# A change to a kernel

A Trainium2 kernel in Tile for eight cores. Each change is traced through the code before it is run; then its result is given, and at the end why.

## The inputs

From the reference program:

~~~python
D_MODEL = 1024
BATCH = 1
SEQ = 512
DEPTH = 1
PLE_DIM = 256
N_ATT_HEADS = 8
ATT_HEAD_DIM = 64
ATT_WIDTH = N_ATT_HEADS * ATT_HEAD_DIM
KV_RANK = 128
N_IDX_HEADS = 8
IDX_HEAD_DIM = 64
TOPK_MAX = 256
Q_BLOCK = 128
D_CONV = 512
CONV_GROUPS = 8
CONV_K = 3
D_FF = 2816
FFN_CONV_K = 3
N_BRANCHES = 2
LN_EPS = 1e-5
DEEPNORM_ALPHA = (2.0 * DEPTH) ** 0.25
DEEPNORM_BETA = (8.0 * DEPTH) ** -0.25
IN_SPLITS = (ATT_WIDTH, KV_RANK, N_IDX_HEADS * IDX_HEAD_DIM, IDX_HEAD_DIM, N_IDX_HEADS,
             D_CONV, D_CONV, D_CONV, D_MODEL, D_MODEL)
IN_WIDTH = sum(IN_SPLITS)
kernel_name = "hybrid_dsa_shortconv_convffn_deepnorm_ple"
~~~

The reference program's inputs, by name, type and shape, before any split over the cores:

~~~text
x: bfloat16 [1, 512, 1024]
p: bfloat16 [1, 1, 512, 256]
ln_emb_g: bfloat16 [1024]
ln_emb_b: bfloat16 [1024]
w_in: bfloat16 [1, 1024, 4808]
b_gate: bfloat16 [1, 2, 1024]
kv_norm_g: bfloat16 [1, 128]
w_uk: bfloat16 [1, 8, 128, 64]
w_uv: bfloat16 [1, 8, 128, 64]
k_idx_ln_g: bfloat16 [1, 64]
k_idx_ln_b: bfloat16 [1, 64]
mix_conv_w: bfloat16 [1, 3, 512]
mix_conv_b: bfloat16 [1, 512]
w_br_att: bfloat16 [1, 512, 1024]
w_br_conv: bfloat16 [1, 512, 1024]
w_o: bfloat16 [1, 1024, 1024]
ln1_g: bfloat16 [1, 1024]
ln1_b: bfloat16 [1, 1024]
w_ffn_up: bfloat16 [1, 1024, 5632]
ffn_conv_w: bfloat16 [1, 3, 5632]
ffn_conv_b: bfloat16 [1, 5632]
w_ffn_down: bfloat16 [1, 2816, 1024]
w_ple_gate: bfloat16 [1, 1024, 1024]
b_ple_gate: bfloat16 [1, 1024]
w_ple: bfloat16 [1, 256, 1024]
ln2_g: bfloat16 [1, 1024]
ln2_b: bfloat16 [1, 1024]
~~~

## The kernel

This version passes the check below. Parts that the changes do not touch are left out, as marked.

~~~python
import numpy as np
import ml_dtypes
from concourse import mybir
import concourse.bass as bass
from concourse.libnrt import PhysicalAddress
from concourse.replica_groups import get_dma_mask_from_physical, logical_to_physical_core_id
BF = mybir.dt.bfloat16
F32 = mybir.dt.float32
FH = mybir.dt.float16
ACTF = mybir.ActivationFunctionType
OP = mybir.AluOpType
AX = mybir.AxisListType
D = 1024
ALPHA = 2.0 ** 0.25
EPS = 1e-5
NEG = -1e30
RG = [list(range(8))]
def input_shard_spec():
    tok = ("core_a", "core_b", "hbm")
    return {
        "x": (None, tok, None),
        "p": (None, None, tok, None),
    }
def kernel(tc, ins, outs):
# ... lines 25 to 36 left out
    with tc.sbuf_pool(name="sb", bufs=1) as sb, tc.sbuf_pool(name="wk", bufs=2) as wk, \
            tc.psum_pool(name="ps", bufs=4) as psb, tc.psum_pool(name="pss", bufs=3) as pss, \
            tc.psum_pool(name="pst", bufs=1) as pst:
        def big(name):
            return psb.tile([128, 512], F32, name=name, tag="big")
        def small(name, shape=(128, 512), dt=F32):
            return pss.tile(list(shape), dt, name=name, tag="small")
        def tpt(name, shape, dt=BF):
            return pst.tile(list(shape), dt, name=name, tag="tp")
        def ld(o, i):
            return sp.dma_start(out=o, in_=i)
        H0 = sb.tile([128, 8, 512], FH, name="H0")
        KK = sb.tile([128, 8, 128], FH, name="KK")
        CC = sb.tile([128, 8, 64], FH, name="CC")
        GA = sb.tile([128, 8, 2, 64], BF, name="GA")
        CY = sb.tile([64, 8, 64], BF, name="CY")
        QL = sb.tile([128, 8, 64], FH, name="QL")
        H1 = [sb.tile([128, 8, w], BF, name=f"H1{j}") for j, w in enumerate((128, 128, 256))]
        H1k = lambda k: H1[min(k // 2, 2)][:, :, 64 * (k - 2 * min(k // 2, 2)):64 * (k - 2 * min(k // 2, 2)) + 64]
        EP = ((0, 2), (2, 5), (5, 8))
        E = [sb.tile([128, 8, 64 * (z - a)], BF, name=f"E{j}") for j, (a, z) in enumerate(EP)]
        OG = [sb.tile([64, 8, w], BF, name=f"OG{j}") for j, w in enumerate((256,) * 4)]
        with tc.collective(replica_groups=RG,
                           shared_outs=[t[:] for t in (H0, KK, CC, QL, GA, CY, *H1, *E, *OG)], sems=16) as cc, \
                tc.manual_schedule():
            sems = list(cc.sems)
            def gather(dst, src):
                s = sems.pop(0)
                inc = cc.remote_dma_broadcast_einops(dst[:], src, remote_sem=s, repeat="R p f -> S p R f")
                cc.wait_inc(s, inc, acquire=[dst[:]])
            def a2a(dst, src):
                s = sems.pop(0)
                inc = cc.remote_dma_broadcast_einops(dst, src, remote_sem=s, rearrange="R P S F -> S P R F")
                cc.wait_inc(s, inc, acquire=[dst])
            idf = sb.tile([128, 256], F32, name="idf")
            dve.memset(idf[:], 0.0)
            ib = sb.tile([128, 128], BF, name="ib")
# ... lines 74 to 76 left out
            wz = sb.tile([128, 512], BF, name="wz")
            dve.memset(wz[:], 0.0)
            half = sb.tile([128, 2], F32, name="half")
            dve.memset(half[:, 0:1], -0.5)
            dve.memset(half[:, 1:2], 0.5)
            def power(o, i, n, e):
                pool.tensor_tensor(out=o, in0=i, in1=half[0:n, e:e + 1], op=OP.pow)
            r8 = lambda v: v.rearrange("(k p) -> k p", p=128)
            row = lambda v: v.rearrange("(o d) -> o d", o=1)
            x_sb = sb.tile([64, D], BF, name="x_sb")
            ld(x_sb[:], ins["x"][0])
            PRa = sb.tile([16, 128], BF, name="PRa")
            act.dma_start(out=PRa[0:8, :], in_=r8(ins["ln_emb_g"][:]))
            ld(PRa[8:16, :], r8(ins["ln_emb_b"][:]))
            gbr = sb.tile([2, D], BF, name="gbr", tag="T5")
            wkq = sb.tile([128, 8, 712], BF, name="wkq", tag="WA")
            w_in = ins["w_in"][0].rearrange("(k p) c -> p k c", p=128)
            ld(wkq[:, :, 640:712], w_in[:, :, 1152:1224])
            ld(gbr[0:1, :], row(ins["ln_emb_g"][:]))
            ld(gbr[1:2, :], row(ins["ln_emb_b"][:]))
            PRb = sb.tile([32, 128], BF, name="PRb")
            dve.memset(PRb[:], 0.0)
# ... lines 99 to 101 left out
            for j in range(2):
                ld(wkq[:, 4 * j:4 * j + 4, 128:640], w_in[:, 4 * j:4 * j + 4, 640:1152])
            ld(wkq[:, :, 0:128], w_in[:, :, 512:640])
            mk_sb = sb.tile([128, 256], BF, name="mk_sb")
            ld(mk_sb[:], c_mk[bass.ds(pid, 1)].rearrange("o p s -> (o p) s"))
            warm = sb.tile([128, 1], F32, name="warm")
            dve.memset(warm[:], 0.0)
            act.activation(out=warm[:], in_=warm[:], func=ACTF.Tanh)
            r8x32 = lambda v: v.rearrange("p (r u) -> p r u", r=8)
            par = lambda v, h: v.rearrange("p (r a u) -> p a r u", r=8, a=2)[:, h]
            def keep_warm(n, alloc):
                d = alloc("wm") if n else None
                for _ in range(n):
                    pe.matmul(d[:], wz[:, 0:128], wz[:], start=True, stop=True)
            tpw = lambda name: tpt(name, [128, 512], F32)
            keep_warm(4, big)
            onec = sb.tile([128, 2], BF, name="onec")
            dve.memset(onec[:, 0:1], 1.0 / 1024.0)
            dve.memset(onec[:, 1:2], -1.0 / 1024.0)
            oner = sb.tile([1, 64], BF, name="oner")
            dve.memset(oner[:], 1.0)
            onef = sb.tile([64, 128], F32, name="onef")
            dve.memset(onef[:], 1.0)
            DL = sb.tile([65, 2, 64], FH, name="DL")
            dve.memset(DL[64:65, 0, :], 0.0)
            dve.memset(DL[64:65, 1, :], 1.0)
            INF = 3.0e38
            srt = sb.tile([128, 129], F32, name="srt")
            mn = sb.tile([128, 130], F32, name="mn")
            dve.memset(mn[:, 128:130], NEG * 0.1)
            fone = sb.tile([128, 1], BF, name="fone")
            dve.memset(fone[:], 1.0)
            dve.memset(srt[:, 0:1], INF)
            PQ = sb.tile([64, 128], BF, name="PQ")
            dve.memset(PQ[:], 0.0)
            PF = sb.tile([32, 352], BF, name="PF")
            dve.memset(PF[:], 0.0)
            qh = sb.tile([128, 4, 128], BF, name="qh")
            ql = sb.tile([128, 4, 128], BF, name="ql")
            dve.memset(qh[:], 0.0)
            dve.memset(ql[:], 0.0)
            mark = sb.tile([1, 4], BF, name="mark")
            cu = wk.tile([64, 514], FH, name="cu", tag="gu")
            pool.memset(cu[:, 0:2], 0.0)
            idh = sb.tile([128, 128], FH, name="idh")
            I2 = sb.tile([128, 64], BF, name="I2")
            dup = sb.tile([128, 2, 128], BF, name="dup")
# ... lines 149 to 152 left out
            st = sb.tile([64, 2, 6], F32, name="st")
# ... lines 154 to 160 left out
            PV = sb.tile([128, 16], F32, name="PV")
            act.copy(PV[:], tp[:])
            GBc = sb.tile([128, 8, 2], BF, name="GBc")
            act.copy(GBc[:], PV[:].rearrange("p (a k) -> p k a", a=2))
            xg = sb.tile([128, 8, 64], F32, name="xg", tag="T1")
            xh = sb.tile([128, 8, 64], BF, name="xh", tag="LNb")
            xl = sb.tile([128, 8, 64], BF, name="xl", tag="LNs")
# ... lines 168 to 170 left out
            mv = sb.tile([64, 2], F32, name="mv")
            dve.bn_aggr(out=mv[:], in_=st[:].rearrange("p a b -> p (a b)"))
            S2 = sb.tile([64, 2], F32, name="S2")
            v2 = sb.tile([64, 1], F32, name="v2")
            rs0 = sb.tile([64, 1], F32, name="rs0")
# ... lines 176 to 179 left out
            for j in range(2):
                dve.tensor_tensor(out=xl[:, K4[j]], in0=xg[:, K4[j]], in1=xh[:, K4[j]], op=OP.subtract)
            keep_warm(3, big)
            GB = sb.tile([2, 72], F32, name="GB")
            pgk = big("pgk")
# ... lines 185 to 191 left out
            R2 = sb.tile([2, 64], F32, name="R2")
            R2b = sb.tile([2, 2, 64], BF, name="R2b")
# ... lines 194 to 201 left out
            dgr = sb.tile([64, 64], F32, name="dgr")
            dve.tensor_scalar(out=dgr[:], in0=idf[0:64, 0:64], scalar1=rs0[:], scalar2=None, op0=OP.mult)
            mvv = sb.tile([64, 2], F32, name="mvv")
            st2 = sb.tile([64, 6], F32, name="st2")
            dve.bn_stats(out=st2[:], in_=pk[:, 0:64])
            wc = sb.tile([64, 8], F32, name="wc")
# ... lines 208 to 210 left out
            rs2 = sb.tile([64, 1], F32, name="rs2")
# ... lines 212 to 218 left out
            PVb = sb.tile([128, 32], F32, name="PVb")
            act.copy(PVb[:], tpb[:])
            col = lambda c: PVb[:, c:c + 1]
            rv = sb.tile([64, 1], F32, name="rv")
# ... lines 223 to 228 left out
            h0y = sb.tile([128, 8, 64], F32, name="h0y", tag="T2")
            h0f = sb.tile([128, 8, 64], F32, name="h0f", tag="HF")
            h0T = sb.tile([128, 8, 64], FH, name="h0T")
            yh = sb.tile([128, 8, 64], BF, name="yh")
            yl = sb.tile([128, 8, 64], BF, name="yl", tag="T3")
# ... lines 234 to 236 left out
            kn = sb.tile([64, 2, 64], F32, name="kn")
# ... lines 238 to 240 left out
            def q_mm(q, t, ks):
                for k in ks:
                    pe.matmul(pqs[t // 2][:, t % 2, :], wkq[:, k, 128 + 128 * t:256 + 128 * t], (yh, yl)[q][:, k, :],
                              start=(q + t % 2 + k == 0), stop=(q == 1 and t % 2 == 1 and k == 7))
            def q_evac(j):
                s2 = slice(2 * j, 2 * j + 2)
                for h in range(2):
                    a, z = 64 * h, 64 * h + 64
                    act.copy(qh[a:z, s2, a:z], pqs[j][a:z])
                for h in range(2):
                    a, z = 64 * h, 64 * h + 64
                    dve.tensor_tensor(out=ql[a:z, s2, a:z], in0=pqs[j][a:z], in1=qh[a:z, s2, a:z], op=OP.subtract)
            def yl_part(j):
                dve.tensor_tensor(out=yl[:, K4[j]], in0=h0y[:, K4[j]], in1=yh[:, K4[j]], op=OP.subtract)
# ... lines 255 to 262 left out
            kc = sb.tile([128, 2, 64], FH, name="kc")
            kf = sb.tile([128, 64], F32, name="kf")
# ... lines 265 to 270 left out
            RSb = sb.tile([128, 64], F32, name="RSb")
            act.copy(RSb[:], prb[:, 0:64])
            rsw = sb.tile([128, 1], F32, name="rsw")
            act.activation(out=rsw[:], in_=prb[:, 64:65], func=ACTF.Copy, scale=float(8 ** -0.5 * 64 ** -0.5))
            wsel = sb.tile([128, 4], F32, name="wsel")
            dve.tensor_scalar(out=wsel[0:64, :], in0=wc[:].rearrange("p (a b) -> p a b", b=2)[:, :, 0],
                              scalar1=rsw[0:64], scalar2=None, op0=OP.mult)
            dve.tensor_scalar(out=wsel[64:128, :], in0=prb[64:128, 72:80].rearrange("p (a b) -> p a b", b=2)[:, :, 1],
                              scalar1=rsw[64:128], scalar2=None, op0=OP.mult)
            for j in range(2):
                dve.tensor_tensor(out=h0f[:, K4[j]], in0=h0y[:, K4[j]], in1=RSb[:].unsqueeze(1).to_broadcast([128, 4, 64]), op=OP.mult)
                act.copy(h0T[:, K4[j]], h0f[:, K4[j]])
            gather(H0, h0T[:].rearrange("p k t -> p (k t)"))
            for j in range(2):
                for t in (2 * j, 2 * j + 1):
                    q_mm(0, t, range(4, 8))
                for t in (2 * j, 2 * j + 1):
                    q_mm(1, t, range(8))
                q_evac(j)
            held = [klast]
            def ldh(o, i):
                d = sp.dma_start(out=o, in_=i)
                if held:
                    tc.add_manual_dep(d.ins, held.pop().ins.name,
                                      mybir.DependencyInfo(mybir.DependencyClass.Sync, mybir.DependencyReason.DATA),
                                      reason="exchange first")
            wgt = sb.tile([128, 2, 8, 128], BF, name="wgt")
            wcx = sb.tile([128, 8, 2, 64], BF, name="wcx")
            wqb = sb.tile([128, 8, 2, 64], BF, name="wqb")
            wuk = sb.tile([128, 64], BF, name="wuk")
            wuv = sb.tile([128, 8, 64], BF, name="wuv")
            for j, c in enumerate((0, 1224)):
                ldh(wqb[:, :, j, :], w_in[:, :, bass.ds(pid * 64 + c, 64)])
            for j in range(2):
                ld(wcx[:, :, j, :], w_in[:, :, bass.ds(pid * 64 + (1736 + 512 * j), 64)])
            ld(wuk[:], ins["w_uk"][0][bass.ds(pid, 1)].rearrange("o r d -> (o r) d"))
            ld(PQ[40:42, :], ins["b_gate"][0][:, bass.ds(pid * 128, 128)])
            ld(PQ[42:45, 0:64], ins["mix_conv_w"][0][:, bass.ds(pid * 64, 64)])
            ld(PQ[45:46, 0:64], ins["mix_conv_b"][:, bass.ds(pid * 64, 64)])
            for j in range(2):
                ld(wgt[:, j], w_in[:, :, bass.ds(pid * 128 + (2760 + 1024 * j), 128)])
            for h in range(2):
                ld(PF[4 * h:4 * h + 3, :], ins["ffn_conv_w"][0][:, bass.ds(pid * 352 + 2816 * h, 352)])
                ld(PF[4 * h + 3:4 * h + 4, :], ins["ffn_conv_b"][:, bass.ds(pid * 352 + 2816 * h, 352)])
            ld(wuv[:], ins["w_uv"][0].rearrange("h r d -> r h d"))
            p_sb = sb.tile([64, 256], BF, name="p_sb")
            ld(p_sb[:], ins["p"][0, 0])
            wpl = sb.tile([128, 2, D], BF, name="wpl")
            ld(wpl[:], ins["w_ple"][0].rearrange("(k p) c -> p k c", p=128))
            Df = sb.tile([128, 4, 64], F32, name="Df")
            Dh = sb.tile([128, 4, 64], BF, name="Dh")
            Dl = sb.tile([128, 4, 64], BF, name="Dl")
            pool.tensor_tensor(out=Df[:], in0=I2[:].unsqueeze(1).to_broadcast([128, 4, 64]),
                               in1=wsel[:].unsqueeze(2).to_broadcast([128, 4, 64]), op=OP.mult)
            pool.tensor_copy(Dh[:], Df[:])
            pool.tensor_tensor(out=Dl[:], in0=Df[:], in1=Dh[:], op=OP.subtract)
            pool.tensor_copy(idh[:], idf[:, 0:128])
            for h in range(2):
                for j in range(2):
                    pool.tensor_copy(dup[:, h, 64 * j:64 * j + 64], ib[:, 64 * h:64 * h + 64])
            rh = sb.tile([128, 4, 512], BF, name="rh", tag="T5")
            rw = sb.tile([128, 4, 512], BF, name="rw", tag="T6")
            psc = small("psc", (128, 256))
            def raw(t):
                pr = big("pr")
                pe.matmul(pr[:], qh[:, t, :], kTs[0], start=True, stop=False)
                pe.matmul(pr[:], qh[:, t, :], kTs[1], start=False, stop=False)
                pe.matmul(pr[:], ql[:, t, :], kTs[0], start=False, stop=True)
                act.activation(out=rh[:, t, :], in_=pr[:], func=ACTF.Relu)
                dve.scalar_tensor_tensor(out=rw[:, t, :], in0=pr[:], scalar=0.0, in1=rh[:, t, :], op0=OP.max, op1=OP.subtract)
            def hsum(t, lo):
                for h in range(2):
                    o = r8x32(psc[64 * h:64 * h + 64, :])
                    if lo:
                        pe.matmul(o, Dh[:, t, :], par(rw[:, t, :], h), start=False, stop=(t == 3))
                    else:
                        pe.matmul(o, Dh[:, t, :], par(rh[:, t, :], h), start=False, stop=False)
                        pe.matmul(o, Dl[:, t, :], par(rh[:, t, :], h), start=False, stop=False)
            for t in range(4):
                raw(t)
            for h in range(2):
                pe.matmul(r8x32(psc[64 * h:64 * h + 64, :]), ib[:, 64 * h:64 * h + 64], r8x32(mk_sb[:]), start=True, stop=False)
            for t in range(4):
                hsum(t, 0)
                if t:
                    hsum(t - 1, 1)
            hsum(3, 1)
            pkc = tpt("pkc", [64, 128], F32)
            for k in range(8):
                pe.matmul(pkc[:], h0T[:, k, :], wkq[:, k, 0:128], start=(k == 0), stop=(k == 7))
            sqj = sb.tile([64, 128], BF, name="sqj")
            ms = sb.tile([64, 1], F32, name="ms")
            act.activation(out=sqj[:], in_=pkc[:], func=ACTF.Square, scale=128.0 ** -0.5, accum_out=ms[:])
            mse = sb.tile([64, 1], F32, name="mse")
            pool.tensor_scalar(out=mse[:], in0=ms[:], scalar1=EPS, scalar2=None, op0=OP.add)
            rc = sb.tile([64, 1], F32, name="rc")
            power(rc[:], mse[:], 64, 0)
            cn = sb.tile([64, 128], FH, name="cn")
            act.activation(out=cn[:], in_=pkc[:], func=ACTF.Copy, scale=rc[:])
            sc = sb.tile([128, 256], F32, name="sc")
            nx = [wk.tile([128, 256], F32, name="nxt") for _ in range(2)]
            def largest(r):
                dve.max(out=srt[:, 1 + 8 * r:9 + 8 * r], in_=(nx[(r + 1) % 2] if r else psc)[:])
            def strike(r):
                dve.match_replace(out=nx[r % 2][:], in_to_replace=srt[:, 1 + 8 * r:9 + 8 * r],
                                  in_values=(nx[(r + 1) % 2] if r else psc)[:], imm_value=-INF)
            NR = 11
            for r in range(NR):
                largest(r)
                if r < NR - 1:
                    strike(r)
                if r == 0:
                    act.copy(sc[:], psc[:])
            def after(i):
                held.append(pool.memset(mark[:, i:i + 1], 0.0))
            pcx, pcb = big("pcx"), big("pcb")
            for k in range(8):
                pe.matmul(pcb[:], wqb[:, k].rearrange("p a c -> p (a c)"), H0[:, :, 64 * k:64 * k + 64], start=(k == 0), stop=(k == 7))
            tpc = tpt("tpc", [128, 64], FH)
            pe.transpose(tpc[:], cn[:], idh[0:64, 0:64])
            cc_ = sb.tile([128, 64], FH, name="ccT")
            act.copy(cc_[:].rearrange("p (a u) -> p a u", a=2), tpc[:].rearrange("p (u a) -> p a u", a=2))
            gather(CC, cc_[:])
            wukT = sb.tile([64, 128], BF, name="wukT")
            tp = small("tpuk", (64, 128), BF)
            pe.transpose(tp[:], wuk[:], ib[:])
            act.copy(wukT[:], tp[:])
            qa = wk.tile([64, 512], FH, name="qa", tag="ua0")
            act.copy(qa[:], pcb[0:64, :])
            gsc = sb.tile([128, 1], F32, name="gsc")
            act.activation(out=gsc[:], in_=col(2), func=ACTF.Copy, scale=0.125)
            pql = small("pql")
            for k in range(8):
                pe.matmul(pcx[:], wcx[:, k].rearrange("p a c -> p (a c)"), H0[:, :, 64 * k:64 * k + 64],
                          start=(k == 0), stop=(k == 7))
                if k == 3:
                    pe.matmul(pql[:], wukT[:], qa[:], start=True, stop=True)
            qs = wk.tile([128, 512], FH, name="qs", tag="ua1")
            act.activation(out=qs[:], in_=pql[:], func=ACTF.Copy, scale=gsc[:])
            a2a(QL[:], qs[:].rearrange("p (s t) -> p s t", s=8))
            after(0)
            wbc = sb.tile([64, 8, D], BF, name="wbc", tag="WC")
            wbv = ins["w_br_conv"][0].rearrange("(k p) c -> p k c", p=64)
            for j in range(2):
                ldh(wbc[:, 4 * j:4 * j + 4], wbv[:, 4 * j:4 * j + 4])
            wo = sb.tile([128, 8, D], BF, name="wo")
            wov = ins["w_o"][0].rearrange("(k p) c -> p k c", p=128)
            ld(wo[:, 0:2], wov[:, 0:2])
            cvb = wk.tile([64, 512], F32, name="cvb", tag="sg")
            act.copy(cvb[:], pcb[64:128, :])
            cvc = wk.tile([64, 512], F32, name="cvc", tag="ua0")
            act.copy(cvc[:], pcx[0:64, :])
            cvx = wk.tile([64, 512], F32, name="cvx", tag="ua1")
            act.copy(cvx[:], pcx[64:128, :])
            pool.tensor_tensor(out=cu[:, 2:514], in0=cvc[:], in1=cvx[:], op=OP.mult)
            PW = sb.tile([128, 64], F32, name="PW")
            PC = sb.tile([128, 3, 32], F32, name="PC")
            tp = small("tpPQ", (128, 64), BF)
            pe.transpose(tp[:], PQ[:], ib[0:64, 0:64])
            act.copy(PW[:], tp[:])
            hb = sb.tile([128, 2], F32, name="hb")
            act.activation(out=hb[:], in_=PW[:, 40:42], func=ACTF.Copy, scale=0.5)
            dgc = sb.tile([64, 3, 64], FH, name="dgc")
            for j in range(3):
                act.activation(out=dgc[:, j, :], in_=idf[0:64, 0:64], func=ACTF.Copy, scale=PW[0:64, 42 + j:43 + j])
            gs = sb.tile([128, 8, 2, 64], BF, name="gs")
            def gate(j, ks=range(8), pg=None):
                pg = pg or small("pg")
                for k in ks:
                    pe.matmul(pg[:], wgt[:, j, k, :], H0[:, :, 64 * k:64 * k + 64], start=(k == 0), stop=(k == 7))
                return pg
            def gate_act(j, pg):
                gt = wk.tile([128, 512], BF, name="gt")
                act.activation(out=gt[:], in_=pg[:], func=ACTF.Tanh, scale=0.5, bias=hb[:, j:j + 1])
                pool.tensor_scalar(out=gs[:, :, j, :], in0=gt[:].rearrange("p (s t) -> p s t", s=8),
                                   scalar1=0.5, scalar2=0.5, op0=OP.mult, op1=OP.add)
            gate_act(0, gate(0))
            pg1 = gate(1, range(2))
            pcv = big("pcv")
            for j in range(3):
                pe.matmul(pcv[0:64, :], dgc[:, j, :], cu[:, j:j + 512], start=(j == 0), stop=(j == 2))
            ca = wk.tile([64, 512], F32, name="ca", tag="ua0")
            act.activation(out=ca[:], in_=pcv[0:64, :], func=ACTF.Identity, bias=PW[0:64, 45:46])
            cy = sb.tile([64, 512], BF, name="cy")
            pool.tensor_tensor(out=cy[:], in0=ca[:], in1=cvb[:], op=OP.mult)
            a2a(CY[:], cy[:].rearrange("p (s t) -> p s t", s=8))
            after(1)
            wba = sb.tile([128, 4, D], BF, name="wba", tag="WD")
            wav = ins["w_br_att"][0].rearrange("(k p) c -> p k c", p=128)
            for j in range(2):
                ldh(wba[:, 2 * j:2 * j + 2], wav[:, 2 * j:2 * j + 2])
            gate(1, range(2, 6), pg1)
            thr = sb.tile([128, 1], F32, name="thr")
            mb = sb.tile([128, 256], BF, name="mb")
            def threshold(lo, hi, sw):
                n = hi - lo + 1
                for h in range(2):
                    dve.tensor_copy(sw[64 * h:64 * h + 64, 0:n], srt[64 - 64 * h:128 - 64 * h, 128 - lo:(127 - hi if hi < 128 else None):-1])
                dve.tensor_tensor(out=mn[:, 129 - n:129], in0=srt[:, lo:hi + 1], in1=sw[:, 0:n], op=OP.min)
                dve.tensor_reduce(out=thr[:], in_=mn[:, 129 - n:130], axis=AX.X, op=OP.max)
            def mask():
                dve.tensor_scalar(out=mb[:], in0=sc[:], scalar1=thr[:], scalar2=NEG, op0=OP.is_lt, op1=OP.mult)
            threshold(128 - 8 * NR, 8 * NR, nx[(NR - 1) % 2])
            fl = sb.tile([128, 1], BF, name="fl")
            dve.tensor_tensor(out=fl[:], in0=srt[:, 8 * NR:8 * NR + 1], in1=thr[:], op=OP.is_gt)
            pfl = small("pfl", (1, 1))
            pe.matmul(pfl[:], fl[:], fone[:], start=True, stop=True)
            gate(1, range(6, 8), pg1)
            gate_act(1, pg1)
            a2a(GA[:].rearrange("p r j t -> p r (j t)"), gs[:].rearrange("p s j t -> p s (j t)"))
            after(2)
            for j in range(1, 4):
                ldh(wo[:, 2 * j:2 * j + 2], wov[:, 2 * j:2 * j + 2])
            mask()
            fli = sb.tile([1, 1], mybir.dt.int32, name="fli")
            dve.tensor_copy(fli[:], pfl[:])
            more = nc.values_load(fli[0:1, 0:1], engines=[mybir.EngineType.DVE], min_val=0, max_val=128)
            with tc.If(more > 0):
                strike(NR - 1)
                for r in range(NR, 16):
                    largest(r)
                    if r < 15:
                        strike(r)
                threshold(0, 128, nx[1])
                mask()
            cN = sb.tile([128, 4, 128], FH, name="cN")
            tp = small("tpcn", (128, 4, 128), FH)
            for r in range(8):
                pe.transpose(tp[64 * (r % 2):64 * (r % 2) + 64, r // 2, :], CC[:, r, :], idh[:])
            act.copy(cN[:], tp[:])
            pls = []
            for t in range(4):
                pl = big("pl")
                pe.matmul(pl[:], QL[:, 2 * t:2 * t + 2, :].rearrange("p h q -> p (h q)"), cTa, start=True, stop=False)
                pls.append(pl)
            GL = sb.tile([65, D], BF, name="GL")
            ld(GL[0:64, :], ins["ln1_g"][:].to_broadcast([64, D]))
            ld(GL[64:65, :], ins["ln1_b"][:])
            bpg = sb.tile([1, D], BF, name="bpg")
            ld(bpg[:], ins["b_ple_gate"][:])
            wup = sb.tile([128, 2, 8, 352], BF, name="wup", tag="WA")
            wupv = ins["w_ffn_up"][0].rearrange("(k p) c -> p k c", p=128)
            for j in range(2):
                for q in range(2):
                    ld(wup[:, j, 4 * q:4 * q + 4],
                       wupv[:, 4 * q:4 * q + 4, bass.ds(pid * 352 + 2816 * j, 352)])
            wpg = sb.tile([128, 8, D], BF, name="wpg", tag="WC")
            wpgv = ins["w_ple_gate"][0].rearrange("(k p) c -> p k c", p=128)
            ld(wpg[:, :, 0:256], wpgv[:, :, 0:256])
            PT = sb.tile([128, 4, 512], FH, name="PT", tag="T5")
            pos = {}
            olT = sb.tile([128, 8, 64], BF, name="olT")
            pats = {}
            atT = sb.tile([128, 4, 64], BF, name="atT")
            nms, exs, sms, dgs = [], [], [], []
            def att_max(t):
                for h in range(2):
                    pe.matmul(par(pls[t][:], h), dup[:, h, :], r8x32(mb[:]), start=False, stop=(h == 1))
                nm = sb.tile([128, 1], F32, name=f"nm{t}")
                dve.tensor_reduce(out=nm[:], in_=pls[t][:], axis=AX.X, op=OP.max, negate=True)
                ex = sb.tile([128, 512], FH, name=f"ex{t}")
                sm = sb.tile([128, 1], F32, name=f"sm{t}")
                act.activation(out=ex[:], in_=pls[t][:], func=ACTF.Exp, bias=nm[:], accum_out=sm[:])
                exs.append(ex)
                sms.append(sm)
            def att_recip(t, eng):
                ri = sb.tile([128, 1], F32, name=f"ri{t}")
                dve.reciprocal(out=ri[:], in_=sms[t][:])
                dg = sb.tile([128, 128], FH, name=f"dg{t}")
                eng.tensor_scalar(out=dg[:], in0=ib[:], scalar1=ri[:], scalar2=1.0, op0=OP.mult, op1=OP.mult)
                dgs.append(dg)
            def att_pp(t, eng):
                pp = big("pp")
                for c in range(4):
                    pe.matmul(pp[:, 128 * c:128 * c + 128], exs[t][:, 128 * c:128 * c + 128], dgs[t][:], start=True, stop=True)
                if eng is act:
                    act.copy(PT[:, t, :], pp[:])
                else:
                    dve.tensor_copy(PT[:, t, :], pp[:])
            def att_out(t):
                if t % 2 == 0:
                    pos[t // 2] = big("po")
                po = pos[t // 2]
                q = 128 * (t % 2)
                for c in range(4):
                    pe.matmul(po[:, q:q + 128], cN[:, c, :], PT[:, t, 128 * c:128 * c + 128],
                              start=(c == 0), stop=(c == 3))
            def att_val(j):
                o = olT[:, 4 * j:4 * j + 4, :].rearrange("p h q -> p (h q)")
                if j == 0:
                    act.activation(out=o, in_=pos[j][:, 0:256], func=ACTF.Copy, scale=col(2))
                else:
                    dve.tensor_scalar(out=o, in0=pos[j][:, 0:256], scalar1=col(2), scalar2=None, op0=OP.mult)
                pats[j] = small("pat", (128, 2, 64))
            def att_val_mm(j):
                for h in range(4 * j, 4 * j + 4):
                    q0 = 64 * (h % 2)
                    pe.matmul(pats[j][q0:q0 + 64, h // 2 - 2 * j, :], wuv[:, h, :], olT[:, h, :], start=True, stop=True)
            pbcs = [small("pbc", (128, 4, 64)) for _ in range(2)]
            gcs = sb.tile([128, 8, 64], F32, name="gcs", tag="T3")
            gcv = sb.tile([128, 8, 64], F32, name="gcv", tag="T4")
            def pbc_mm(ms):
                for m in ms:
                    for r in range(8):
                        pe.matmul(pbcs[m // 4][:, m % 4, :], wbc[:, r, 128 * m:128 * m + 128], CY[:, r, :], start=(r == 0), stop=(r == 7))
            def gate_conv(j):
                act.copy(gcs[:, K4[j]], pbcs[j][:])
                pool.tensor_tensor(out=gcv[:, K4[j]], in0=gcs[:, K4[j]], in1=GA[:, K4[j], 1, :], op=OP.mult)
            for t in range(4):
                att_max(t)
                if t == 2:
                    att_recip(0, pool)
            att_recip(1, pool)
            pbc_mm(range(6))
            att_recip(2, pool)
            att_pp(0, dve)
            att_recip(3, dve)
            gate_conv(0)
            keep_warm(1, tpw)
            att_pp(1, act)
            keep_warm(1, tpw)
            att_pp(2, dve)
            att_pp(3, act)
            att_out(0)
            att_out(1)
            att_val(0)
            att_out(2)
            att_out(3)
            att_val(1)
            att_val_mm(0)
            act.copy(atT[:, 0:2], pats[0][:])
            pbc_mm(range(6, 8))
            att_val_mm(1)
            dve.tensor_copy(atT[:, 2:4], pats[1][:])
            gate_conv(1)
            pbas = [tpt("pba", [128, 4, 64], F32), big("pba")[:, 0:256].rearrange("p (m t) -> p m t", m=4)]
            def pba_mm(j, ks):
                for m in range(4):
                    for k in ks:
                        pe.matmul(pbas[j][:, m, :], wba[:, k, 512 * j + 128 * m:512 * j + 128 * m + 128], atT[:, k, :],
                                  start=(m + k == 0), stop=(m == 3 and k == 3))
            for ks in (range(2), range(2, 4)):
                for j in range(2):
                    pba_mm(j, ks)
            mg1 = sb.tile([128, 8, 64], F32, name="mg1", tag="T1")
            mgT = sb.tile([128, 8, 64], BF, name="mgT")
            pwos = [small("pwo", (128, 4, 64)) for _ in range(2)]
            def pwo_mm(j, ks):
                for m in range(4):
                    for k in ks:
                        pe.matmul(pwos[j][:, m, :], wo[:, k, 512 * j + 128 * m:512 * j + 128 * m + 128], mgT[:, k, :],
                                  start=(m + k == 0), stop=(m == 3 and k == 7))
            tp = small("tpp", (128, 2, 64), BF)
            for k in range(2):
                pe.transpose(tp[:, k, :], p_sb[:, 128 * k:128 * k + 128], ib[0:64, 0:64])
            pTs = sb.tile([128, 2, 64], BF, name="pTs")
            act.copy(pTs[:], tp[:])
            tp = small("tpPF", (128, 3, 32), BF)
            for i in range(3):
                w = 128 if i < 2 else 96
                pe.transpose(tp[0:w, i, :], PF[:, 128 * i:128 * i + w], ib[0:32, 0:32])
            PCv = lambda a, b: (PC[0:(128 if b <= 2 else 96), a:b])
            for a, b in ((0, 2), (2, 3)):
                w = 128 if b <= 2 else 96
                act.copy(PC[0:w, a:b, 0:4], tp[0:w, a:b, 0:4])
                act.activation(out=PC[0:w, a:b, 4:8], in_=tp[0:w, a:b, 4:8], func=ACTF.Copy, scale=0.5)
            for j in range(2):
                K2 = [slice(4 * j + 2 * q, 4 * j + 2 * q + 2) for q in range(2)]
                for q in range(2):
                    dve.tensor_tensor(out=mg1[:, K2[q]], in0=pbas[j][:, 2 * q:2 * q + 2, :], in1=GA[:, K2[q], 0, :], op=OP.mult)
                for q in range(2):
                    dve.tensor_tensor(out=mgT[:, K2[q]], in0=mg1[:, K2[q]], in1=gcv[:, K2[q]], op=OP.add)
                if j == 0:
                    for q in range(2):
                        for h in range(2):
                            pwo_mm(h, range(2 * q, 2 * q + 2))
                else:
                    for h in range(2):
                        pwo_mm(h, range(4, 8))
            class LN:
                def __init__(self, name, gl):
                    self.n, self.gl = name, gl
                    self.y = sb.tile([128, 8, 64], F32, name=name + "y", tag="T2")
                    self.yb = sb.tile([128, 8, 64], BF, name=name + "yb", tag="LNb")
                    self.ysq = sb.tile([128, 8, 64], BF, name=name + "sq", tag="LNs")
                    self.pm = tpt(name + "pm", [64, 3], F32)
                def stats(self, j):
                    s = K4[j]
                    dve.tensor_copy(self.yb[:, s], self.y[:, s])
                    act.activation(out=self.ysq[:, s], in_=self.y[:, s], func=ACTF.Square)
                def stats_mm(self, warm=3):
                    keep_warm(warm, big)
                    for j in range(2):
                        for q, t in ((0, self.yb), (1, self.ysq)):
                            for k in range(4 * j, 4 * j + 4):
                                pe.matmul(self.pm[:, 2 * q:2 + q], t[:, k, :], onec[:, 0:2 - q], start=(q + k == 0), stop=(q == 1 and k == 7))
                def rstd(self):
                    n, s = self.n, self.pm
                    v = sb.tile([64, 2], F32, name=n + "v")
                    dve.tensor_scalar(out=v[:, 0:1], in0=s[:, 0:1], scalar1=s[:, 1:2], scalar2=s[:, 2:3], op0=OP.mult, op1=OP.add)
                    dve.tensor_scalar(out=v[:, 1:2], in0=v[:, 0:1], scalar1=EPS, scalar2=EPS, op0=OP.add, op1=OP.max)
                    self.rm = sb.tile([64, 1], F32, name=n + "rm")
                    power(self.rm[:], v[:, 1:2], 64, 0)
                def coef(self, fill):
                    n = self.n
                    self.rstd()
                    dve.tensor_scalar(out=DL[0:64, 0, :], in0=ib[0:64, 0:64], scalar1=self.rm[:], scalar2=None, op0=OP.mult)
                    dve.tensor_scalar(out=DL[0:64, 1, :], in0=ib[0:64, 0:64], scalar1=self.rm[:], scalar2=self.pm[:, 1:2],
                                      op0=OP.mult, op1=OP.mult)
                    self.ab = []
                    fill()
                    for j in range(2):
                        ab = big(n + "ab")
                        for k in range(4):
                            c = 512 * j + 128 * k
                            pe.matmul(ab[:, 128 * k:128 * k + 128], self.gl[:, c:c + 128],
                                      DL[:].rearrange("p a t -> p (a t)"), start=True, stop=True)
                        self.ab.append(ab[:].rearrange("p (k a t) -> p k a t", k=4, a=2))
                    self.z = sb.tile([128, 8, 64], F32, name=n + "z", tag="T3")
                def mul(self, j):
                    dve.tensor_tensor(out=self.z[:, K4[j]], in0=self.y[:, K4[j]], in1=self.ab[j][:, :, 0, :], op=OP.mult)
                def add(self, j, o):
                    return dve.tensor_tensor(out=o[:, K4[j]], in0=self.z[:, K4[j]], in1=self.ab[j][:, :, 1, :], op=OP.add)
            plv = sb.tile([128, 8, 64], F32, name="plv")
            def ple_value():
                ppl = small("ppl", (128, 8, 64))
                for m in range(8):
                    for k in range(2):
                        pe.matmul(ppl[:, m, :], wpl[:, k, 128 * m:128 * m + 128], pTs[:, k, :], start=(k == 0), stop=(k == 1))
                act.activation(out=plv[:], in_=ppl[:], func=ACTF.Copy, scale=0.5)
                keep_warm(4, big)
                return plv
            l1 = LN("l1", GL)
            for j in range(2):
                dve.scalar_tensor_tensor(out=l1.y[:, K4[j]], in0=h0f[:, K4[j]], scalar=ALPHA, in1=pwos[j][:], op0=OP.mult, op1=OP.add)
                act.activation(out=l1.ysq[:, K4[j]], in_=l1.y[:, K4[j]], func=ACTF.Square)
            for j in range(2):
                dve.tensor_copy(l1.yb[:, K4[j]], l1.y[:, K4[j]])
            l1.stats_mm()
            l1.coef(ple_value)
            keep_warm(3, tpw)
            h1T = sb.tile([128, 8, 64], BF, name="h1T")
            h1f = sb.tile([128, 8, 64], F32, name="h1f")
            def l1_mul(k, n):
                dve.tensor_tensor(out=l1.z[:, k:k + n], in0=l1.y[:, k:k + n], in1=l1.ab[k // 4][:, k % 4:k % 4 + n, 0, :], op=OP.mult)
            def l1_add(k, n):
                held.append(dve.tensor_tensor(out=h1T[:, k:k + n], in0=l1.z[:, k:k + n], in1=l1.ab[k // 4][:, k % 4:k % 4 + n, 1, :], op=OP.add))
                gather(H1[k // 2], h1T[:, k:k + n].rearrange("p k t -> p (k t)"))
            l1_mul(0, 2)
            l1_mul(2, 2)
            l1_add(0, 2)
            l1_add(2, 2)
            l1_mul(4, 4)
            l1_add(4, 4)
            for j in range(2):
                l1.add(j, h1f)
            wdn = sb.tile([128, 3, D], BF, name="wdn", tag="WB")
            for i in range(3):
                w = 128 if i < 2 else 96
                ldh(wdn[0:w, i], ins["w_ffn_down"][0][bass.ds(pid * 352 + i * 128, w), :])
            for q in range(2):
                ldh(wpg[:, 4 * q:4 * q + 4, 256:1024], wpgv[:, 4 * q:4 * q + 4, 256:1024])
            gb2 = sb.tile([64, 2, D], BF, name="gb2", tag="T5")
            ld(gb2[:, 0], ins["ln2_g"][:].to_broadcast([64, D]))
            ld(gb2[:, 1], ins["ln2_b"][:].to_broadcast([64, D]))
            pgt = sb.tile([128, 8, 64], F32, name="pgt", tag="T4")
            res = sb.tile([128, 8, 64], F32, name="res", tag="HF")
            def ple(m0, n):
                ppg = small("ppg", (128, n, 64))
                c = [128 * (m0 + m) for m in range(n)]
                for m in range(n):
                    pe.matmul(ppg[:, m, :], bpg[:, c[m]:c[m] + 128], oner[:], start=(m == 0), stop=False)
                for m in range(n):
                    for k in range(8):
                        pe.matmul(ppg[:, m, :], wpg[:, k, c[m]:c[m] + 128], h1T[:, k, :], start=False, stop=(m == n - 1 and k == 7))
                ms = slice(m0, m0 + n)
                act.activation(out=pgt[:, ms], in_=ppg[:], func=ACTF.Tanh, scale=0.5)
                dve.scalar_tensor_tensor(out=plv[:, ms], in0=pgt[:, ms], scalar=1.0, in1=plv[:, ms], op0=OP.add, op1=OP.mult)
                dve.scalar_tensor_tensor(out=res[:, ms], in0=h1f[:, ms], scalar=ALPHA, in1=plv[:, ms], op0=OP.mult, op1=OP.add)
            ple(0, 2)
            fT = sb.tile([128, 3, 512], BF, name="fT", tag="T6")
            W3 = (128, 128, 96)
            pus, uas = {}, {}
            def up_mm(i, h, ks):
                w = W3[i]
                if (i, h) not in pus:
                    pus[i, h] = big("pu")
                for k in ks:
                    pe.matmul(pus[i, h][0:w, :], wup[:, h, k, 128 * i:128 * i + w],
                              H1k(k), start=(k == 0), stop=(k == 7))
            def up_evac(i, h):
                w, r, pu = W3[i], 4 * h, pus[i, h]
                ua = wk.tile([128, 512], F32, name=f"ua{h}")
                act.activation(out=ua[0:w, :], in_=pu[0:w, :], func=ACTF.Identity, scale=PC[0:w, i, r + 2:r + 3], bias=PC[0:w, i, r + 3:r + 4])
                uas[i, h] = ua
            def up_tap(i, h, d):
                w, r, pu, ua = W3[i], 4 * h + 2 - d, pus[i, h], uas[i, h]
                dve.scalar_tensor_tensor(out=ua[0:w, d:512], in0=pu[0:w, 0:512 - d], scalar=PC[0:w, i, r:r + 1],
                                         in1=ua[0:w, d:512], op0=OP.mult, op1=OP.add)
            def up_gate(i):
                w = W3[i]
                sg = wk.tile([128, 512], F32, name="sg")
                act.activation(out=sg[0:w, :], in_=uas[i, 0][0:w, :], func=ACTF.Tanh, scale=0.5)
                gu = wk.tile([128, 512], F32, name="gu")
                if i < 2:
                    pool.tensor_tensor(out=gu[0:w, :], in0=uas[i, 0][0:w, :], in1=sg[0:w, :], op=OP.mult)
                    pool.tensor_tensor(out=gu[0:w, :], in0=gu[0:w, :], in1=uas[i, 0][0:w, :], op=OP.add)
                else:
                    dve.scalar_tensor_tensor(out=gu[0:w, :], in0=sg[0:w, :], scalar=1.0, in1=uas[i, 0][0:w, :],
                                             op0=OP.add, op1=OP.mult)
                return gu
            def up_fin(i, gu):
                w = W3[i]
                dve.tensor_tensor(out=fT[0:w, i, :], in0=gu[0:w, :], in1=uas[i, 1][0:w, :], op=OP.mult)
# ... lines 785 to 799 left out
            D2a = sb.tile([128, 4096], BF, name="D2a", tag="WD")
            D2 = [D2a[:, 512 * a:512 * z].rearrange("p (s m t) -> p s m t", s=8, t=64) for a, z in EP]
            pds = {}
            def down_mm(m, iis):
                if m not in pds:
                    pds[m] = (big, big, small, small, small, tpw, big, big)[m]("pd")
                for i in iis:
                    w = W3[i]
                    pe.matmul(pds[m][:], wdn[0:w, i, 128 * m:128 * m + 128], fT[0:w, i, :], start=(i == 0), stop=(i == 2))
            def down_ev(m):
                j = next(j for j, (a, z) in enumerate(EP) if m < z)
                o = D2[j][:, :, m - EP[j][0], :]
                src = pds[m][:].rearrange("p (s t) -> p s t", s=8)
                if m == 7:
                    act.copy(o[:, 0:4], src[:, 0:4])
                    dve.tensor_copy(o[:, 4:8], src[:, 4:8])
                elif m % 2 == 0:
                    act.copy(o, src)
                else:
                    dve.tensor_copy(o, src)
# ... lines 820 to 824 left out
            for j, (a, z) in enumerate(EP):
                for m in range(a, z):
                    down_mm(m, (1, 2) if m == 7 else (2,))
                    down_ev(m)
                a2a(E[j][:], D2[j].rearrange("p s m t -> p s (m t)"))
            l2 = LN("l2", None)
            yT = [big("yT") for _ in range(2)]
            def to_rows(j):
                for k in range(4 * j, 4 * j + 4):
                    pe.transpose(yT[j][0:64, 128 * (k - 4 * j):128 * (k - 4 * j) + 128], l2.y[:, k, :], idf[:, 0:128])
            def merge(j):
                a, z = EP[j]
                pf = small("pf", (128, z - a, 64))
                for r in range(8):
                    pe.matmul(pf[:].rearrange("p m t -> p (m t)"), ib[:], E[j][:, r, :], start=(r == 0), stop=(r == 7))
                dve.tensor_tensor(out=l2.y[:, a:z], in0=res[:, a:z], in1=pf[:], op=OP.add)
                act.activation(out=l2.ysq[:, a:z], in_=l2.y[:, a:z], func=ACTF.Square)
                dve.tensor_copy(l2.yb[:, a:z], l2.y[:, a:z])
# ... lines 843 to 851 left out
            orow = sb.tile([64, D], BF, name="orow", tag="T4")
            ov = out[0].rearrange("(r q) c -> q r c", q=64)
            QC = [(256 * q, 256 * q + 256) for q in range(4)]
            ot = [sb.tile([64, 512], F32, name="ot", tag=("T1", "T3")[j]) for j in range(2)]
            def centre(a, z):
                j = a // 512
                dve.scalar_tensor_tensor(out=ot[j][:, a - 512 * j:z - 512 * j], in0=yT[j][0:64, a - 512 * j:z - 512 * j],
                                         scalar=l2.pm[:, 1:2], in1=gb2[:, 0, a:z], op0=OP.add, op1=OP.mult)
# ... lines 860 to 866 left out
            so = [sems.pop(0) for _ in QC]
            for arm in tc.SwitchCoreId([mybir.EngineType.Pool, mybir.EngineType.SP], n=128):
                me = arm.logical % 8
                phys = [logical_to_physical_core_id(arm.logical - me + r, arm.node_id_4) for r in range(8)]
                mask = [get_dma_mask_from_physical(ph, phys[0]) for ph in phys]
                to = PhysicalAddress.from_phys(phys[0], node_id=arm.node_id_4)
                for j, (a, z) in enumerate(QC):
                    cc.remote_dma(OG[j][:, me, :], orow[:, a:z], remote_sem=so[j],
                                  pid=to.pnc, routing_id=to.rid, dma_engine_mask=mask[me])
                if me == 0:
                    for j, (a, z) in enumerate(QC):
                        cc.wait_inc(so[j], sum(bin(m).count("1") for m in mask), acquire=[OG[j][:]])
                        sp.dma_start(out=ov[:, :, a:z], in_=OG[j][:])
~~~

## The check

Each version is built for the chip and then run in the instruction-level simulator with its race detector on. The run must end, and the outputs must be finite and agree with the reference within bounds. A version can fail by a data race, a semaphore race, a deadlock, NaN or inf, wrong values, a read of memory that it has not written, or a refusal by the build. The simulator fills memory that was never written with NaN and refuses most reads of bytes that still belong to an earlier tile. Tile gives a tile its slot at its first write; tiles of one tag take their slots in the order in which the code first writes them, while other ready work may be reordered; a deadlock over slots is found when the kernel is built.

## Change 1, to the kernel above

~~~diff
--- before.py
+++ after.py
@@ -415,7 +415,8 @@
                 ldh(wbc[:, 4 * j:4 * j + 4], wbv[:, 4 * j:4 * j + 4])
             wo = sb.tile([128, 8, D], BF, name="wo")
             wov = ins["w_o"][0].rearrange("(k p) c -> p k c", p=128)
-            ld(wo[:, 0:2], wov[:, 0:2])
+            for j in range(2):
+                ld(wo[:, 2 * j:2 * j + 2], wov[:, 2 * j:2 * j + 2])
             cvb = wk.tile([64, 512], F32, name="cvb", tag="sg")
             act.copy(cvb[:], pcb[64:128, :])
             cvc = wk.tile([64, 512], F32, name="cvc", tag="ua0")
@@ -459,7 +460,8 @@
             wav = ins["w_br_att"][0].rearrange("(k p) c -> p k c", p=128)
             for j in range(2):
                 ldh(wba[:, 2 * j:2 * j + 2], wav[:, 2 * j:2 * j + 2])
-            gate(1, range(2, 6), pg1)
+            ld(wo[:, 4:6], wov[:, 4:6])
+            gate(1, range(2, 4), pg1)
             thr = sb.tile([128, 1], F32, name="thr")
             mb = sb.tile([128, 256], BF, name="mb")
             def threshold(lo, hi, sw):
@@ -475,24 +477,6 @@
             dve.tensor_tensor(out=fl[:], in0=srt[:, 8 * NR:8 * NR + 1], in1=thr[:], op=OP.is_gt)
             pfl = small("pfl", (1, 1))
             pe.matmul(pfl[:], fl[:], fone[:], start=True, stop=True)
-            gate(1, range(6, 8), pg1)
-            gate_act(1, pg1)
-            a2a(GA[:].rearrange("p r j t -> p r (j t)"), gs[:].rearrange("p s j t -> p s (j t)"))
-            after(2)
-            for j in range(1, 4):
-                ldh(wo[:, 2 * j:2 * j + 2], wov[:, 2 * j:2 * j + 2])
-            mask()
-            fli = sb.tile([1, 1], mybir.dt.int32, name="fli")
-            dve.tensor_copy(fli[:], pfl[:])
-            more = nc.values_load(fli[0:1, 0:1], engines=[mybir.EngineType.DVE], min_val=0, max_val=128)
-            with tc.If(more > 0):
-                strike(NR - 1)
-                for r in range(NR, 16):
-                    largest(r)
-                    if r < 15:
-                        strike(r)
-                threshold(0, 128, nx[1])
-                mask()
             cN = sb.tile([128, 4, 128], FH, name="cN")
             tp = small("tpcn", (128, 4, 128), FH)
             for r in range(8):
@@ -581,14 +565,31 @@
                 if t == 2:
                     att_recip(0, pool)
             att_recip(1, pool)
-            pbc_mm(range(6))
+            gate(1, range(4, 8), pg1)
+            gate_act(1, pg1)
+            a2a(GA[:].rearrange("p r j t -> p r (j t)"), gs[:].rearrange("p s j t -> p s (j t)"))
+            after(2)
+            ldh(wo[:, 6:8], wov[:, 6:8])
+            mask()
+            fli = sb.tile([1, 1], mybir.dt.int32, name="fli")
+            dve.tensor_copy(fli[:], pfl[:])
+            more = nc.values_load(fli[0:1, 0:1], engines=[mybir.EngineType.DVE], min_val=0, max_val=128)
+            with tc.If(more > 0):
+                strike(NR - 1)
+                for r in range(NR, 16):
+                    largest(r)
+                    if r < 15:
+                        strike(r)
+                threshold(0, 128, nx[1])
+                mask()
+            pbc_mm(range(4))
             att_recip(2, pool)
             att_pp(0, dve)
             att_recip(3, dve)
             gate_conv(0)
-            keep_warm(1, tpw)
+            pbc_mm((4,))
             att_pp(1, act)
-            keep_warm(1, tpw)
+            pbc_mm((5,))
             att_pp(2, dve)
             att_pp(3, act)
             att_out(0)
~~~

### Trace

1. The diff, hunk by hunk.
   - Hunk 1: after `after(0)`, one plain `ld` of `wo[:, 0:2]` becomes two, covering `wo[:, 0:4]`, on the sync queue.
   - Hunk 2: after the `wba` loads, `ld(wo[:, 4:6])` is added. `gate(1, range(2, 6), pg1)` shrinks to `range(2, 4)`. It touches PSUM tile `pg1`, tag `small`.
   - Hunk 3: a block is removed from before `cN`: the last part of gate 1, `gate_act(1, pg1)`, the `GA` exchange, `after(2)`, the `wo` loads, `mask()`, the `fli` copy, `values_load` and the `If` body.
   - Hunk 4: that block returns after the `for t in range(4): att_max(t)` loop and `att_recip(1, pool)`, with `gate(1, range(4, 8), pg1)` and a single `ldh(wo[:, 6:8])`. `pbc_mm(range(6))` becomes `range(4)`, then `(4,)` and `(5,)`. Two `keep_warm(1, tpw)` calls go.

2. The `wo` pieces. Hunk 1 with j=0 writes `wo[:, 0:2]` and with j=1 writes `wo[:, 2:4]`. Hunk 2 writes 4:6 and hunk 4 writes 6:8. All eight k rows are covered once. The readers are `pwo_mm(h, range(0,2))`, `range(2,4)` and `range(4,8)`, all later than the four loads in the code. The tag is its own (`wo`), in a pool with one slot per tag, so no other tile takes those bytes. Coverage is complete.

3. The `held` list. `after(1)` pushes a marker, and `ldh(wba[:, 0:2])` pops it. `after(2)` pushes the next, and `ldh(wo[:, 6:8])` pops it. `l1_add` pushes three more later, which the `wdn` and `wpg` loads pop. No marker crosses to another load. Each marker of `after` is a Pool memset at `mark[:, i:i+1]` with i=2 still inside four columns.

4. The accumulation group in `pg1`. The k values are 0 and 1 (`range(2)`), then 2 and 3, then 4 to 7. `start` is true at k=0 only and `stop` at k=7 only. Between these parts the tensor engine now runs `pfl`, the `tpcn` transposes, the `pl` matmuls and the mask matmuls. Does any of them clear the written bits of `pg1`'s bank? By the Trainium skill's PSUM page, a first matmul clears the bits of its own 2 KiB bank over the quadrants it writes. Live tiles lie in separate banks, because PSUM tiles are padded to a bank, and `pg1` is still live. The partial sum survives.

5. Slots of `small` (three). Live in order: `pg1` is held until `gate_act(1, pg1)`, and `pfl` is held until `dve.tensor_copy(fli[:], pfl[:])`, both now later. `tpcn` needs the third slot, which the earlier `pg` or `tpPQ` frees through `gate_act(0, ...)` or `act.copy(PW[:], tp[:])`. `tpcn` is freed by `act.copy(cN[:], tp[:])`. The first `pbc` takes a slot at `pbc_mm(range(4))`, after `tpcn`. The second takes one at `pbc_mm((4,))`, after `gate_act` has freed `pg1`. `pat` j=0 follows the `pfl` copy. No tile waits for a reader that stands behind it, and three slots suffice.

6. Slots of `big` (four). `pls` holds four `pl` tiles and each is last read by the Exp in `att_max(t)`. The moved block writes no `big` tile. `pp` follows as before. Nothing changes here.

7. The sync queue. `ld(wpg[:, :, 0:256])` has tag `WC`, which `wbc` holds until `pbc_mm(range(6, 8))`. That load now stands ahead of `ldh(wo[:, 6:8])` on the same queue. Could this be a cycle? `wo[:, 6:8]` is first needed by `pwo_mm(h, range(4, 8))`, after `pbc_mm(range(6, 8))` on the tensor engine. The matmuls that free `WC` need `CY`, `wbc` and a `small` slot, not `wo`. The load becomes late but does not close a ring. Which queue the `GA` exchange is issued from is inside the `cc` calls and is not printed, so no ring through it is shown.

8. `gate_conv(0)` reads `pbcs[0]`, m = 0 to 3, all written by `pbc_mm(range(4))`. `pbc_mm((4,))` and `((5,))` write `pbcs[1]`, slices 0 and 1, and `range(6, 8)` writes slices 2 and 3 before `gate_conv(1)`. It also reads `GA[:, K4[0], 1, :]`, whose exchange and `wait_inc` come earlier in the moved block. These reads are served.

9. The mask. Who reads what `mask()` writes? `att_max(t)` issues `pe.matmul(par(pls[t][:], h), dup[:, h, :], r8x32(mb[:]), start=False, stop=(h == 1))`, so the moving operand is `mb`. The writers of `mb` are `dve.tensor_scalar(out=mb[:], in0=sc[:], scalar1=thr[:], ...)` in `mask()`, and nothing else in the printed code. `mb = sb.tile([128, 256], BF, name="mb")` only names the tile and writes no bytes.

10. The calls to `mask()` now. The first stands in hunk 4, after the whole `att_max` loop, and the second is inside the `If` that follows it. `def mask()` itself and `threshold(128 - 8 * NR, 8 * NR, ...)` stay before `cN`, and they write only `mn`, `thr` and the scratch. Between the creation of `mb` and `att_max(0)` every line is printed, and none writes `mb`.

11. By hand: t=0, h=0 reads `mb[:]`, all 256 columns on 128 partitions, before any write. t=0, h=1 does the same, and so do t=1, 2 and 3, which makes eight matmuls. Can dependency tracking turn the order round? Dependencies follow the order of access in the code: a read before the write makes the write wait for the read, never the reverse. The block is also under `tc.manual_schedule()`. `mb` has its own tag, and its slot comes only with its first write, so the read meets a tile with no bytes behind it.

12. If such a read were let through, the bytes would be NaN fill, and `pls[t]`, `nm` and the Exp would turn NaN. That consequence comes after the read itself. Even with real bytes the attention would be unmasked. Both lie behind the same unwritten read.

13. `more` and the `If`. `fli` is written by the copy from `pfl` before `values_load`. `nx[(NR - 1) % 2]` = `nx[0]` was scratch for the first threshold, and `strike(10)` writes `nx[0]` from `nx[1]`, last written by `strike(9)`. `nx[1]` is untouched by the moved lines. This is as sound as its position allows.

14. Weighing. The added loads, the split gate accumulation, the slots and the sync queue all close. The read of `mb` in `att_max(0)` does not: its only writer stands after all four calls, on every schedule and every core. The forecast is a refused read of memory never written, at the first mask matmul. NaN values or a complaint from the build about the unwritten tile are the lesser alternatives.

Verdict before the run: it reads memory that it has not written, or goes out of bounds (chance of passing: 2 in 100).

### Result

The version read memory that it had not written, or went out of bounds.

~~~text
concourse.bass_interp.WorkerFailure: Worker process crashed during simulation: 2 (exit code 1)
Worker 2 raised RuntimeError: Attempt to read data for sbuf tensor mb_661 (id: 120) accessed memory that's uninitialized
~~~

## Trying a fix

Steps 9 to 11 found this fault: `mb_661` in the message is the tile `mb`, read by the mask matmuls of `att_max` ahead of both `mask()` calls. A repair must put the threshold decision, `mask()` and the `If`, before that loop; the gate and exchange can stay moved.

~~~diff
--- before.py
+++ after.py
@@ -478,4 +478,16 @@
             pfl = small("pfl", (1, 1))
             pe.matmul(pfl[:], fl[:], fone[:], start=True, stop=True)
+            mask()
+            fli = sb.tile([1, 1], mybir.dt.int32, name="fli")
+            dve.tensor_copy(fli[:], pfl[:])
+            more = nc.values_load(fli[0:1, 0:1], engines=[mybir.EngineType.DVE], min_val=0, max_val=128)
+            with tc.If(more > 0):
+                strike(NR - 1)
+                for r in range(NR, 16):
+                    largest(r)
+                    if r < 15:
+                        strike(r)
+                threshold(0, 128, nx[1])
+                mask()
             cN = sb.tile([128, 4, 128], FH, name="cN")
             tp = small("tpcn", (128, 4, 128), FH)
@@ -571,16 +583,4 @@
             after(2)
             ldh(wo[:, 6:8], wov[:, 6:8])
-            mask()
-            fli = sb.tile([1, 1], mybir.dt.int32, name="fli")
-            dve.tensor_copy(fli[:], pfl[:])
-            more = nc.values_load(fli[0:1, 0:1], engines=[mybir.EngineType.DVE], min_val=0, max_val=128)
-            with tc.If(more > 0):
-                strike(NR - 1)
-                for r in range(NR, 16):
-                    largest(r)
-                    if r < 15:
-                        strike(r)
-                threshold(0, 128, nx[1])
-                mask()
             pbc_mm(range(4))
             att_recip(2, pool)
~~~

`mb` is written in full before `att_max(0)`, and the optional second mask also precedes it. `pg1` stays open across the `If`, but holds its own `small` slot, with two left for `pfl` and `tpcn`; the `fli` copy frees `pfl` early. The remaining risk is the late `GA` exchange and `wo[:, 6:8]` behind the `wpg` load, which waits for `pbc_mm(range(6, 8))`. Those matmuls need neither, so no ring appears. A pass is likely. Chance of passing: 87 in 100.

The patched version passed the check.

The run confirms that the patched version passes the check; it was not run on a chip. The patch cures the fault and adds no order beyond what the mask needs: `mask()` and the `If` again precede `cN`. It gives up only the late place of the threshold decision. The split gate, the late `GA` exchange, the `wo` pieces and the `pbc_mm` pieces stay; no run tested any of these alone.

## Why change 1 failed

The rule comes from the message: a matmul's read of SBUF bytes that nothing has written is refused. Dependencies follow the code, so a write that stands later waits for the earlier reads and cannot overtake them. The original kernel was protected by having `mask()` before `cN`.

A chip would be harmed too, by the code, though not run: the matmuls would add whatever SBUF held to all four score tiles, and the later mask would reach no score.

The trace in hindsight. The forecast of the trace was right, and steps 9 and 10 decided it. Three side claims are false. Step 13 says "`nx[1]` is untouched by the moved lines": the moved `If` writes it in `strike(11)`, `strike(13)` and `threshold(0, 128, nx[1])`, though all of these come after `strike(10)` has read it. Step 3 says "three more later, which the `wdn` and `wpg` loads pop": `l1_add` pushes three, and the three `wdn` loads pop all of them, leaving none for `wpg`. Step 11 says "the read meets a tile with no bytes behind it": the program was built, and the simulator refused a read of a placed tensor whose bytes were uninitialized. That settles the doubt in step 14 between a build complaint and a refused read.

The patched version keeps the split gate, the late `wo` load and the `pbc` pieces, and its pass agrees with steps 4 and 7. It frees `pfl` earlier, so it does not test the slot order of step 5; for that, the failing version got through the build, where a deadlock over slots is found. Step 7 rested partly on unprinted exchange queues.

To carry over. When a block is moved past a loop, list every tile it writes, including those written inside helpers such as `mask()`, and check that each reader in the skipped code still has a writer before it. A helper's definition or a `tile()` call left in place writes nothing.
